# A change to a kernel

A Trainium2 kernel in Tile. Each change is traced through the code before it is run; then its result is given, and at the end why.

## The inputs

From the reference program:

~~~python
D_MODEL = 1024
BATCH = 1
SEQ = 128
DEPTH = 1
DEC_BATCH = 1
DEC_SEQ = 512
PAST_LEN = 128
GRID_W = 64
FFT_GROUPS = 4
FFT_GC = 128
FFT_W = FFT_GROUPS * FFT_GC
SGU_GROUPS = 4
SGU_GC = 128
SGU_W = SGU_GROUPS * SGU_GC
SGU_CHUNK = 128
GLA_H = 4
GLA_DK = 128
GLA_DV = 256
GLA_LR = 16
GLA_GATE_NORM = 16.0
GLA_CHUNK = 64
D_FF = 2816
N_BRANCH = 3
N_ADA = 6
LN_EPS = 1e-5
SPLITS = [FFT_W, SGU_W, SGU_W, GLA_H * GLA_DK, GLA_H * GLA_DK, GLA_H * GLA_DV, GLA_H * GLA_DV, 2 * GLA_LR, N_BRANCH * D_MODEL]
D_IN = sum(SPLITS)
kernel_name = "hybrid_fourier_sgu_gla_diffusion_step"
_first_inputs = setup_inputs
_narrow_inputs = setup_inputs
~~~

The reference program's inputs, by name, type and shape:

~~~text
x_prompt: float32 [1, 128, 1024]
x_sample: float32 [1, 512, 1024]
state_gla: float32 [1, 1, 2, 4, 128, 256]
c: float32 [1, 1024]
c_ctx: float32 [1024]
w_in: float32 [1, 1024, 7712]
b_merge: float32 [1, 3, 1024]
w_fft_out: float32 [1, 512, 1024]
sgu_g: float32 [1, 512]
sgu_ws: float32 [1, 4, 128, 128]
sgu_b: float32 [1, 4, 128]
w_sgu_out: float32 [1, 512, 1024]
gla_w2: float32 [1, 2, 16, 512]
gla_b: float32 [1, 2, 512]
gla_norm_g: float32 [1, 256]
w_gla_out: float32 [1, 1024, 1024]
w_o: float32 [1, 1024, 1024]
ln1_g: float32 [1, 1024]
ln1_b: float32 [1, 1024]
w_ada: float32 [1, 1024, 6144]
b_ada: float32 [1, 6144]
w_up: float32 [1, 1024, 5632]
w_dw: float32 [1, 3, 3, 2816]
b_dw: float32 [1, 2816]
w_down: float32 [1, 2816, 1024]
ln2_g: float32 [1, 1024]
ln2_b: float32 [1, 1024]
~~~

## The kernel

This version passes the check below. Parts that the changes do not touch are left out, as marked.

~~~python
import math
from contextlib import ExitStack
import numpy as np
import concourse.bass as bass
import concourse.tile as tile
from concourse import mybir
from concourse._compat import with_exitstack
F32 = mybir.dt.float32
F32R = mybir.dt.float32r
I32 = mybir.dt.int32
U32 = mybir.dt.uint32
AF = mybir.ActivationFunctionType
ALU = mybir.AluOpType
PSUM = bass.MemoryType.PSUM
P = 128
D = 1024
KT = D // P
TP = 128
TS = 512
T = TP + TS
NT = T // P
H = 4
DK = 128
DV = 256
LR = 16
CH = 64
DFF = 2816
NF = DFF // P
PARTS = [range(0, 6), range(6, 14), range(14, 22)]
N_CHUNKS = 152
VL = DV + 2 * LR
LAG = 11
AHEAD = 2
N3 = 1, 1, 0
U21 = 3
WARM = 36
HOOK = 2, 7
FFT_FILL = 8, 2
MANUAL3 = {mybir.EngineType.PE, mybir.EngineType.DVE, mybir.EngineType.Activation}
GRID_W = 64
GRID_H = TS // GRID_W
NFQ = 258
EPS = 1e-5
ALPHA = 2.0 ** 0.25
MAGIC = float(0x5F3759DF - 0x400000 - 0x40000000)
HALVES = ((0, 320), (320, 320))
TILES = ((0, 384), (384, 256))
C_A, C_U, C_SV, C_Q, C_K, C_V, C_R, C_LR, C_GM = 0, 512, 1024, 1536, 2048, 2560, 3584, 4608, 4640
PB_ADA, PB_MERGE, PB_GLAB, PB_GNORM, PB_SGUG, PB_BDW, PB_WDW = 0, 32, 56, 64, 66, 70, 92
N_PAR = PB_WDW + 9 * NF
CI_ID, CI_MF, CI_MB, CI_S2 = 0, 128, 256, 384
CI_SB = CI_S2 + 2 * KT
N_CST = CI_SB + 256
def pack_weights(w, plan):
    out = np.zeros((N_CHUNKS, P, 1024), np.float32)
    for n, s in enumerate(plan):
        if s[0] == "vl":
            for i, k in enumerate(range(3 * s[1], min(3 * s[1] + 3, KT))):
                rows = slice(k * P, (k + 1) * P)
                out[n, :, i * VL:i * VL + DV] = w["w_in"][rows, C_V:C_V + DV]
                out[n, :, i * VL + DV:(i + 1) * VL] = w["w_in"][rows, C_LR:C_LR + 2 * LR]
        elif s[0] == "w2":
            for r in range(3):
                for d in range(2):
                    out[n, r * 32 + d * LR:r * 32 + (d + 1) * LR, d * 512:(d + 1) * 512] = w["gla_w2"][d]
        elif s[0] == "cm":
# ... lines 67 to 87 left out
        for nh in range(2):
# ... lines 89 to 92 left out
def pack_params(w):
    def cols(v):
        v = v.reshape(-1)
        return v.reshape(v.size // P, P).T
    ba = w["b_ada"].reshape(6, D)
    gb = w["gla_b"].reshape(2, H, DK)
    return np.concatenate(
        [cols(ba[1]), cols(ba[0]), cols(ba[4]), cols(ba[3]), cols(w["b_merge"]), cols(gb),
         cols(w["gla_norm_g"]), cols(w["sgu_g"]), cols(w["b_dw"]), cols(w["w_dw"])],
        axis=1,
    )
def const_tables():
# ... lines 105 to 107 left out
    same = (m // CH) == (l // CH)
# ... lines 109 to 117 left out
    cs = np.concatenate([np.cos(a), np.sin(a)], axis=1)
    pr = np.concatenate([np.cos(a), -np.sin(a)], axis=1) / math.sqrt(TP * P)
    t = np.arange(TS)
    f = np.arange(NFQ)
# ... lines 122 to 125 left out
    f32 = np.float32
    return c, np.concatenate([cs, pr], axis=1).astype(f32), tk.astype(f32)
@with_exitstack
def layer_kernel(ctx, tc, wst, wada, par, cst, ftab, ttab, cond, x, state, sgub, wst_t, rows, bg, y, snew):
    nc = tc.nc
    V, A, PE = nc.vector, nc.scalar, nc.tensor
    plan = {}
    names = {"n": 0}
    def nm(s):
        names["n"] += 1
        return f"{s}_{names['n']}"
    cp = ctx.enter_context(tc.tile_pool(name="cp", bufs=1))
    strm = ctx.enter_context(tc.tile_pool(name="strm", bufs=2))
    hp = ctx.enter_context(tc.tile_pool(name="hp", bufs=16))
    gop = ctx.enter_context(tc.tile_pool(name="gop", bufs=16))
    mp = ctx.enter_context(tc.tile_pool(name="mp", bufs=8))
    pps = ctx.enter_context(tc.tile_pool(name="pps", bufs=2, space=PSUM))
    p1s = ctx.enter_context(tc.tile_pool(name="p1s", bufs=4, space=PSUM))
    def ppt(s="pp"):
        return pps.tile([P, 2, 512], F32, tag="pp", name=nm(s))
    def p1t(s="p1"):
        return p1s.tile([P, 512], F32, tag="p1", name=nm(s))
    def ht():
        return hp.tile([P, T], F32R, tag="h", name=nm("h"))
    def got(dt=F32R):
        return gop.tile([P, T], dt, tag="go", name=nm("go"))
    def mt():
        return mp.tile([P, T], F32, tag="m", name=nm("m"))
    def pv(pp):
        return pp[:, :, 0:320]
    def tv(t):
        return t.rearrange("p (a b) -> p a b", a=2)
    def low(out, src, hi):
        V.tensor_tensor(out, src, hi.bitcast(F32), op=ALU.subtract)
    def raw_chunk(src):
        r = strm.tile([P, 1024], F32, tag="raw", name=nm("raw"))
        nc.sync.dma_start(out=r, in_=src)
        return r
    def ada_chunk(pool, i):
        r = pool.tile([P, 4 * NFQ], F32, tag="rawa", bufs=2, name=nm("rawa"))
        nc.sync.dma_start(out=r[:, 0:1024], in_=wada[i])
        return r
    def raw_weights(*spec):
        i = plan.setdefault(spec, len(plan))
        return raw_chunk(wst[i])
    def chunk(*spec):
        return split(raw_weights(*spec))
    def split(r):
        wh = strm.tile([P, 1024], F32R, tag="wh", bufs=4, name=nm("wh"))
        wl = strm.tile([P, 1024], F32R, tag="wl", bufs=4, name=nm("wl"))
        A.copy(wh, r)
        low(wl, r, wh)
        return wh, wl
    def mm3(out, l, r, start, stop):
        PE.matmul(out, lhsT=l[0], rhs=r[0], start=start, stop=False)
        PE.matmul(out, lhsT=l[0], rhs=r[1], start=False, stop=False)
        PE.matmul(out, lhsT=l[1], rhs=r[0], start=False, stop=stop)
    def sl(pair, s):
        return pair[0][:, s], pair[1][:, s]
    def proj_cm(pp, w, acts, off=0):
        for _ in proj_steps(pp, w, acts, off):
            pass
    def proj_steps(pp, w, acts, off=0):
        n = len(acts)
        for o, (g0, gn) in zip((pp[:, 0], pp[:, 1]), HALVES):
            for k in range(n):
                mm3(o[:, 0:gn], sl(w, slice(off + k * P, off + (k + 1) * P)),
                    sl(acts[k], slice(g0, g0 + gn)), k == 0, k == n - 1)
                yield
    def proj_step(banks, w, acts, k):
        for o, (g0, gn) in zip(banks, HALVES):
            mm3(o[:, 0:gn], sl(w, slice(k * P, (k + 1) * P)), sl(acts[k], slice(g0, g0 + gn)),
                k == 0, k == KT - 1)
    def newton_steps(pool, var, n, pre, scale=1.0):
        hv = pool.tile([P, n], F32, tag=pre + "hv", name=nm(pre + "hv"))
        yy = pool.tile([P, n], F32, tag=pre + "y", name=nm(pre + "y"))
        tt = pool.tile([P, n], F32, tag=pre + "t", name=nm(pre + "t"))
# ... lines 203 to 218 left out
    def newton(pool, var, n, pre, scale=1.0):
        yy, steps = newton_steps(pool, var, n, pre, scale)
        for _ in steps:
            pass
        return yy
    def weave(*streams):
        streams = [iter(s_) for s_ in streams]
        while streams:
            for s_ in list(streams):
                try:
                    f = next(s_)
                except StopIteration:
                    streams.remove(s_)
                    continue
                if f is not None:
                    f()
    def stats(pool, src, pre):
        n = src.shape[1] // 512
        st = pool.tile([P, n, 6], F32, tag=pre + "st", name=nm(pre + "st"))
        mv = pool.tile([P, 2], F32, tag=pre + "mv", name=nm(pre + "mv"))
        for i in range(n):
            V.bn_stats(st[:, i, :], src[:, i * 512:(i + 1) * 512])
        V.bn_aggr(mv, st.rearrange("p a b -> p (a b)"))
        return mv[:, 0:1], newton(pool, mv[:, 1:2], 1, pre)
    def bc(ap, n):
        return ap.to_broadcast(list(ap.shape[:-1]) + [n])
    cs_t = cp.tile([P, CI_SB], F32, name="cst")
    par_t = cp.tile([P, N_PAR], F32, name="par")
# ... lines 247 to 249 left out
    half = cp.tile([P, 26], F32, name="half")
    mod = cp.tile([P, 2, KT, 4], F32, name="mod")
    sel16 = cs_t[:, CI_S2:CI_S2 + 2 * KT]
    csil_w = cp.tile([P, KT, 46], F32, name="csil")
    csil = csil_w[:, :, 14:46]
    Tz = [cp.tile([P, P], F32, name=f"tz{i}") for i in range(2)]
    Uz = [cp.tile([P, P], F32, name=f"uz{i}") for i in range(2)]
    def pcol(base, i):
        return par_t[:, base + i:base + i + 1]
    def ada_cm(pool, which, js, raws, pa):
        n = len(js)
        def step(j):
            e, r_ = js.index(j), raws(j)
            for i in range(2):
                for g in range(4):
                    r = 2 * g + i
                    PE.matmul(pa[32 * g:32 * g + 32, 0:256], lhsT=csil_w[:, r, 14 - 2 * e:46 - 2 * e],
                              rhs=r_[r // 4][:, (r % 4) * 256:(r % 4 + 1) * 256],
                              start=(e == 0 and i == 0), stop=(e == n - 1 and i == 1))
            if e == n - 1:
                part = pool.tile([P, 256], F32, tag="adap", bufs=1, name=nm("adap"))
                A.copy(part, pa[:, 0:256])
                return part
        def spread(part):
            pb = [pa[:, 256 + 16 * i:256 + 16 * i + 2 * n] for i in range(2)]
            for i in range(2):
                PE.matmul(pb[i], lhsT=part[:, i * P:(i + 1) * P], rhs=sel16[:, 0:2 * n], start=True, stop=True)
            for i in range(2):
                b0 = PB_ADA + 16 * which + 8 * i + js[0]
                o = mod[:, which, js[0]:js[0] + n, 2 * i:2 * i + 2]
                V.tensor_tensor(o, pb[i].rearrange("p (j c) -> p j c", c=2),
                                par_t[:, b0:b0 + n].rearrange("p (j c) -> p j c", c=1).to_broadcast([P, n, 2]),
                                op=ALU.add)
                if i == 0:
                    V.tensor_scalar(o, o, 1.0, None, op0=ALU.add)
        return step, spread
    def ada_row(pool, out, which, n0):
        pas, parts = {}, {}
        def products(nh, c, r):
            for i in range(2):
                for g in range(4):
                    PE.matmul(pas[nh][32 * g:32 * g + 32, c], lhsT=csil[:, 2 * g + i, :], rhs=r[g][i],
                              start=(i == 0), stop=(i == 1))
        def half(nh):
            pas[nh] = p1t("adar")
            products(nh, slice(0, 512), [ada_pair(n0 + nh * 4 + g) for g in range(4)])
        def quarter(nh, q, pool):
            if q == 0:
                pas[nh] = p1t("adar")
            c = slice(q * 256, (q + 1) * 256)
            r = pool.tile([P, 4, 2, 256], F32, tag="rawq", name=nm("rawq"))
            src = wada[n0 + nh * 4:n0 + nh * 4 + 4].rearrange("g p (i c) -> p g i c", i=2)
            for g in range(4):
                nc.sync.dma_start(out=r[:, g], in_=src[:, g, :, c])
            products(nh, c, [[r[:, g, i] for i in range(2)] for g in range(4)])
        def take(nh):
            parts[nh] = pool.tile([P, 512], F32, tag="adar", bufs=2, name=nm("adar"))
            if nh:
                V.tensor_copy(parts[nh], pas[nh])
            else:
                A.copy(parts[nh], pas[nh])
        def finish(nh):
            part = parts[nh]
            brow = pool.tile([2, 512], F32, tag="brow", bufs=1, name=nm("brow"))
            nc.sync.dma_start(out=brow, in_=bg[which, nh * 512:(nh + 1) * 512].partition_broadcast(2))
            hi = pool.tile([P, 512], F32R, tag="adah", bufs=1, name=nm("adah"))
            lo = pool.tile([P, 512], F32R, tag="adal", bufs=1, name=nm("adal"))
            V.tensor_tensor(part[0:2, :], part[0:2, :], brow, op=ALU.add)
            A.copy(hi, part)
            low(lo, part, hi)
            for cd in range(2):
                pb = p1t("adab")
                PE.matmul(pb, lhsT=selb[:, cd * P:(cd + 1) * P], rhs=hi, start=True, stop=False)
                PE.matmul(pb, lhsT=selb[:, cd * P:(cd + 1) * P], rhs=lo, start=False, stop=True)
                A.copy(out[:, cd, nh * 512:(nh + 1) * 512], pb)
        return half, quarter, take, finish
    def ada_pair(i):
        pair = [mt()[:, 0:512] for _ in range(2)]
        for e, r in enumerate(pair):
            nc.sync.dma_start(out=r, in_=wada[i, :, e * 512:(e + 1) * 512])
        return pair
    def norm_stats(pool, a, sums, junk, pre):
        nmu = pool.tile([P, 1], F32, tag=pre + "nmu", name=nm(pre + "nmu"))
        ssq = pool.tile([P, 1], F32, tag=pre + "ssq", name=nm(pre + "ssq"))
        if len(sums) == 2:
            V.tensor_scalar(nmu, sums[0], sums[1], -1.0 / D, op0=ALU.add, op1=ALU.mult)
        else:
            V.tensor_scalar(nmu, sums[0], -1.0 / D, None, op0=ALU.mult)
        A.activation(junk, a, AF.Square, bias=nmu, accum_out=ssq)
        return nmu, newton(pool, ssq, 1, pre, 1.0 / D)
    def modulate(hi, tmp, src, which, k, cd, eng):
        sc = mod[:, which, k, cd:cd + 1]
        sh = mod[:, which, k, 2 + cd:3 + cd]
        A.activation(hi, src, AF.Identity, bias=sh, scale=sc)
        if eng is A:
            A.activation(tmp, src, AF.Identity, bias=sh, scale=sc)
        else:
            V.tensor_scalar(tmp, src, sc, sh, op0=ALU.mult, op1=ALU.add)
    A.preload_act_table_set("natural_log_exp_and_others")
    first = {}
    with tc.tile_pool(name="p0", bufs=1, reuse_waits="tile") as p0:
        xa = p0.tile([P, NT, D], F32, name="xa")
        cc = p0.tile([P, KT, 2], F32, name="cc")
        ce = p0.tile([P, KT, 2], F32, name="ce")
        zero = p0.tile([P, P], mybir.dt.bfloat16, name="zero")
        raws = {}
        def load_ada(k):
            for i in range(2):
                r = p0.tile([P, 1024], F32, tag="wa", bufs=6, name=nm("wa"))
                nc.sync.dma_start(out=r, in_=wada[2 * k + i])
                raws[k, i] = r
        def load_first(name, spec):
            r = raw_weights(*spec)
            wh = strm.tile([P, 1024], F32R, tag="wh", bufs=4, name=nm("wh"))
            wl = strm.tile([P, 1024], F32R, tag="wl", bufs=4, name=nm("wl"))
            first[name] = wh, wl
            fill[name] = r
# ... lines 367 to 388 left out
        def col(tag, n=1):
            return p0.tile([P, n], F32, name=nm(tag))
        def fill_h(name):
            A.copy(first[name][0], fill[name])
        def fill_l(name):
            low(first[name][1], fill[name], first[name][0])
        def turn_x(t):
            pp = ppt("xT")
            flat = pp.rearrange("p a b -> p (a b)")
            for k in range(KT):
                PE.transpose(flat[:, k * P:(k + 1) * P], xa[:, t, k * P:(k + 1) * P], ident)
            return flat
        def turn_halves(t):
            out = [p1t("xT"), p1t("xT")]
            for k in range(KT):
                PE.transpose(out[k // 4][:, (k % 4) * P:(k % 4 + 1) * P], xa[:, t, k * P:(k + 1) * P], ident)
            return out
        def warm(o, n):
            for _ in range(n):
                PE.matmul(o[:, 0:P], lhsT=zero, rhs=zero, start=True, stop=True)
        def make_h(k):
            tmp = p0.tile([P, T], F32, tag="htmp", bufs=2, name=nm("htmp"))
            hi, lo = ht(), ht()
            c = slice(k * P, (k + 1) * P)
            modulate(hi[:, 0:TP], tmp[:, 0:TP], xa[:, 0, c], 0, k, 0, V)
            v4 = lambda a: a[:, TP:].rearrange("p (t n) -> p t n", n=P)
            modulate(v4(hi), v4(tmp), xa[:, 1:NT, c], 0, k, 1, V)
            low(lo, tmp, hi)
            h.append((hi, lo))
        def bn(t):
            st = p0.tile([P, 2, 6], F32, name=nm("st"))
            mv = col("mv", 2)
            ops = [lambda i=i: V.bn_stats(st[:, i, :], xa[:, t, i * 512:(i + 1) * 512]) for i in range(2)]
            return mv, ops + [lambda: V.bn_aggr(mv, st.rearrange("p a b -> p (a b)"))]
        def sums(t):
            s_ = col("sum")
            junk = p0.tile([P, D], mybir.dt.bfloat16, tag="junk", bufs=1, name=nm("junk"))
            A.activation(junk, xa[:, t, :], AF.Identity, accum_out=s_)
            return s_, col("nmu"), col("var")
        def squares(t, s_, nmu, var):
            V.tensor_scalar(nmu, s_, -1.0 / (32 * D), None, op0=ALU.mult)
            junk = p0.tile([P, D], mybir.dt.bfloat16, tag="junk", bufs=1, name=nm("junk"))
            A.activation(junk, xa[:, t, :], AF.Square, bias=nmu, scale=1.0 / 32, accum_out=var)
        def apply_v(t, mu, rs):
            V.tensor_scalar(xa[:, t, :], xa[:, t, :], mu, rs, op0=ALU.subtract, op1=ALU.mult)
        def apply_a(t, nmu, rs):
            V.tensor_scalar(nmu, nmu, 32.0, rs, op0=ALU.mult, op1=ALU.mult)
            A.activation(xa[:, t, :], xa[:, t, :], AF.Identity, bias=nmu, scale=rs)
        def ada_two(k, pa):
            return ada_cm(p0, 0, range(k, k + 2), lambda j: [raws[j, i] for i in range(2)], pa)
        with tc.manual_schedule(engines=MANUAL3):
            V.memset(zero, 0.0)
            V.memset(csil_w, 0.0)
# ... lines 442 to 450 left out
            r0, st = newton_steps(p0, mv0[:, 1:2], 1, "s0")
            weave(st, [lambda: V.tensor_scalar(ce, ce, 1.0, None, op0=ALU.add), lambda: V.reciprocal(ce, ce),
                       lambda: V.tensor_tensor(csil[:, :, 0:2], cc, ce, op=ALU.mult), None, None, None,
                       lambda: squares(1, *s1)])
            apply_v(0, mv0[:, 0:1], r0)
            t0 = turn_x(0)
# ... lines 457 to 461 left out
            mv4, ops = bn(4)
            weave(st1, st2, [None, lambda: squares(3, *s3)] + ops)
            apply_a(1, s1[1], r1)
            A.copy(xa[:, 0, :], t0)
            warm(wm, 72)
            r3, st3 = newton_steps(p0, s3[2], 1, "s3")
            r4, st4 = newton_steps(p0, mv4[:, 1:2], 1, "s4")
            weave([lambda: apply_v(2, mv2[:, 0:1], r2)], st3, st4)
            t2 = turn_halves(2)
            t1 = turn_x(1)
# ... lines 472 to 480 left out
            fill_h("vl0")
            part = ada(1)
            t3 = turn_x(3)
            fill_l("vl0")
            spread(part)
            A.copy(xa[:, 3, :], t3)
            warm(wm, WARM)
# ... lines 488 to 491 left out
            def v_step(k):
                w, c = first[f"vl{k // 3}"], k % 3 * VL
                for t in range(NT):
                    mm3(vb[t][:, 0:VL], sl(h[k], slice(t * P, (t + 1) * P)), sl(w, slice(c, c + VL)),
                        k == 0, k == KT - 1)
            def q_step(k):
                proj_step((qb[:, 0], qb[:, 1]), first["q"], h, k)
            def refill(name):
                fill_h(name)
                fill_l(name)
# ... lines 502 to 505 left out
            ada(2)
            part = ada(3)
            q_step(0)
            for k in range(1, KT):
                if k in (1, 3, 5):
                    spread(part)
                if k + 1 < KT:
                    make_h(k + 1)
# ... lines 514 to 518 left out
                if k < 5:
                    part = ada(k + 3)
                q_step(k)
                if k == 5:
# ... lines 523 to 533 left out
                elif k == 6:
                    wk0 = chunk("cm", "w_in", C_K)
    m, opened = [], {}
    fill = []
    def more(n):
        while n and fill:
            try:
                next(fill[0])
                n -= 1
            except StopIteration:
                fill.pop(0)
    def run(g):
        for _ in g:
            pass
    def gate_steps(branch, j, pool=None):
        w = chunk("cm", "w_in", C_GM + branch * D + j * P)
        pp = ppt("gm")
        yield from proj_steps(pp, w, h)
        g = pool.tile([P, T], F32, tag="gate", bufs=3, name=nm("gate")) if pool else mt()
        A.activation(tv(g), pv(pp), AF.Tanh, bias=half[:, branch * 8 + j:branch * 8 + j + 1], scale=0.5)
        opened[branch, j] = g
    def gate(pool, branch, j):
        if (branch, j) not in opened:
            run(gate_steps(branch, j, pool))
        return opened.pop((branch, j))
    oT = []
    with tc.tile_pool(name="pg", bufs=1, reuse_waits="tile") as pg:
        def tmp_t():
            return pg.tile([P, T], F32, tag="tmp", bufs=3, name=nm("tmp"))
        def c10(t):
            return t.rearrange("p (c l) -> p c l", l=CH)
        def c5(t):
            return t.rearrange("p (s c l) -> p s c l", c=2, l=CH)
        G, qs, ks, vs, sils, prep = {}, {}, {}, {}, {}, {}
        def gate_chain(hd, d):
# ... lines 569 to 573 left out
            c0 = hd * DK
            for z, (g0, gn) in zip(zs, HALVES):
                PE.matmul(z[:, 0:gn], lhsT=w2[d][0:96, c0:c0 + DK], rhs=lrs[0:96, g0:g0 + gn],
                          start=True, stop=True)
            yield
            bias = pcol(PB_GLAB, d * H + hd)
            e, lmin, g_ = tmp_t(), tmp_t(), got(F32)
            views = [(z[:, 0:gn], e[:, g0:g0 + gn], lmin[:, g0:g0 + gn]) for z, (g0, gn) in zip(zs, HALVES)]
            if d and not hd:
                views = [(pv(zp), tv(e), tv(lmin))]
            for z, e_, l_ in views:
# ... lines 585 to 597 left out
        def gates(hd, dirs=range(2)):
            for d in dirs:
                run(gate_chain(hd, d))
        def scaled(hd, which, banks):
            s_, store = ((DK ** -0.5, qs), (1.0, ks))[which]
            dst = pg.tile([P, T], F32, tag="qk"[which], bufs=2, name=nm("qk"))
            store[hd] = dst
            if isinstance(banks, tuple):
                for o, (g0, gn) in zip(banks, HALVES):
                    A.mul(dst[:, g0:g0 + gn], o[:, 0:gn], s_)
            else:
                A.mul(tv(dst), pv(banks), s_)
        def proj_qk(hd, which, w=None):
            if w is None:
                w = chunk("cm", "w_in", (C_Q, C_K)[which] + hd * DK)
            pp = ppt("qkp")
            yield from proj_steps(pp, w, h)
            scaled(hd, which, pp)
        def keep_v(t, o, copy):
            vt = pg.tile([P, DV], F32, tag=f"v{t}", bufs=2, name=nm("v"))
            copy(vt, o)
            return vt
        wvs, early = {}, {}
        def proj_v(hd, ts):
            if hd not in vs:
                wv = [early.pop(("v", hd, k0), None) or chunk("tm", "w_in", C_V + hd * DV, DV, k0)
                      for k0 in (0, 4)]
                wvs[hd] = [sl(wv[kk // 4], slice((kk % 4) * DV, (kk % 4 + 1) * DV)) for kk in range(KT)]
# ... lines 626 to 634 left out
        def proj_r(hd, i):
            w = early.pop(("r", hd, i), None) or chunk("cm", "w_in", C_R + hd * DV + i * P)
            pp = ppt("rp")
            yield from proj_steps(pp, w, h)
            sr = pg.tile([P, T], F32, tag="silr", bufs=2, name=nm("silr"))
            A.activation(tv(sr), pv(pp), AF.Tanh, scale=0.5)
            V.scalar_tensor_tensor(tv(sr), tv(sr), 1.0, pv(pp), op0=ALU.add, op1=ALU.mult)
            sils[hd, i] = sr
        def prepare_steps(hd):
            q, k = qs.pop(hd), ks.pop(hd)
            qx = pg.tile([P, NT, 6, CH], F32, tag="qx", name=nm("qx"))
# ... lines 646 to 648 left out
            for d in range(2):
                last = c10(g_[d])[:, :, CH - 1:CH] if d == 0 else c10(g_[d])[:, :, 0:1]
                dl.append(tmp_t())
                de.append(pg.tile([P, 2 * NT, 1], F32, tag="dec", bufs=4, name=nm("dec")))
# ... lines 653 to 665 left out
            for d in range(2):
                d2 = pg.tile([P, NT, 1], F32, tag="dec2", bufs=4, name=nm("dec2"))
# ... lines 668 to 682 left out
        def prepare(hd):
            run(prepare_steps(hd))
        os2 = {}
        def attend(hd, hooks=()):
# ... lines 687 to 689 left out
            S = [{}, {}]
            for d in range(2):
                s0 = pg.tile([P, DV], F32, tag=f"S{d}{1 if d == 0 else 4}", name=nm("S"))
# ... lines 693 to 695 left out
            def turn(s):
                p1 = p1t("kdTp")
                for d in range(2):
                    PE.transpose(p1[:, d * P:(d + 1) * P], kds[d][:, s * P:(s + 1) * P], ident)
                kdT[s] = pg.tile([P, 256], F32, tag="kdT", bufs=4, name=nm("kdT"))
                A.copy(kdT[s], p1[:, 0:256])
            def advance(d, s):
                p1 = p1t("dS")
                PE.matmul(p1[:, 0:DV], lhsT=kdT[s][:, d * P:(d + 1) * P], rhs=v[s], start=True, stop=True)
                if s == 0:
                    so = pg.tile([P, DV], F32, tag="jk", bufs=1, name=nm("so"))
                    A.copy(so, p1[:, 0:DV])
                    nc.sync.dma_start(out=snew[d, hd], in_=so)
                else:
                    n = s + 1 if d == 0 else s - 1
                    sn = pg.tile([P, DV], F32, tag=f"S{d}{n}", name=nm("S"))
                    V.scalar_tensor_tensor(sn, S[d][s], dec2[d][:, s], p1[:, 0:DV], op0=ALU.mult, op1=ALU.add)
                    S[d][n] = sn
            ats = {}
            def scores(s):
# ... lines 716 to 725 left out
                at = pg.tile([P, P], F32, tag="at", bufs=2, name=nm("at"))
                V.tensor_tensor(at, tz, uz, op=ALU.add)
                ats[s] = at
            ms = pg.tile([P, NT], F32, tag="ms", bufs=2, name=nm("ms"))
            os_ = {}
            def output(s):
                po = p1t("op")
                PE.matmul(po[:, 0:DV], lhsT=ats[s], rhs=v[s], start=True, stop=(s == 0))
                if s:
                    PE.matmul(po[:, 0:DV], lhsT=qx[:, s, 0:2, :], rhs=S[0][s], start=False, stop=False)
                    PE.matmul(po[:, 0:DV], lhsT=qx[:, s, 4:6, :], rhs=S[1][s], start=False, stop=True)
                ot = pg.tile([P, DV], F32, tag=f"o{s}", name=nm("o"))
                V.tensor_copy(ot, po[:, 0:DV])
                jk = pg.tile([P, DV], F32, tag="jk", bufs=1, name=nm("jk"))
                A.activation(jk, po[:, 0:DV], AF.Square, scale=1.0 / 16, accum_out=ms[:, s:s + 1])
                os_[s] = ot
            def go(*ops):
                for f, *a_ in ops:
                    f(*a_)
                more(1)
                hooks["n"] = hooks.get("n", 0) + 1
                if hooks["n"] in hooks:
                    gates(*hooks[hooks["n"]])
                    more(1)
# ... lines 750 to 768 left out
        def finish(hd):
            os_, ms = os2.pop(hd)
            rs = newton(pg, ms, NT, "go")
            for s in range(NT):
                V.tensor_scalar(os_[s], os_[s], rs[:, s:s + 1], None, op0=ALU.mult)
            prs = [p1t("oTp") for _ in range(3)]
            for s in range(NT):
                for i in range(2):
                    o = prs[i][:, s * P:(s + 1) * P] if s < 4 else prs[2][:, i * P:(i + 1) * P]
                    PE.transpose(o, os_[s][:, i * P:(i + 1) * P], ident)
            for i in range(2):
                sr = sils.pop((hd, i))
                for o, c in ((prs[i], slice(0, 512)), (prs[2][:, i * P:(i + 1) * P], slice(512, T))):
                    V.scalar_tensor_tensor(sr[:, c], o, half[:, 24 + i:25 + i], sr[:, c],
                                           op0=ALU.mult, op1=ALU.mult)
                hi, lo = got(), got()
                A.copy(hi, sr)
                low(lo, sr, hi)
                oT.append((hi, lo))
        with tc.manual_schedule(engines=MANUAL3):
            lr3, lrs = got(F32), got()
            lrT = [vlast[0:96, 1, 0:512], vlast[0:96, 0, 320:448]]
# ... lines 791 to 796 left out
            for t in range(NT):
                PE.transpose(lrT[t // 4][:, t % 4 * P:(t % 4 + 1) * P], lr3[:, t * 96:(t + 1) * 96], ident)
            kb = p1t("k"), p1t("k")
            for k in range(3):
                proj_step(kb, wk0, h, k)
            for o, c in zip(lrT, (slice(0, 512), slice(512, T))):
                A.copy(lrs[0:96, c], o)
                V.tensor_tensor(lrs[32:64, c], o[32:64], lrs[32:64, c].bitcast(F32), op=ALU.subtract)
# ... lines 805 to 808 left out
            vs[0] = [v0[t] for t in range(NT)]
            wq1 = chunk("cm", "w_in", C_Q + DK)
            chains = [gate_chain(0, d) for d in range(2)]
            for k in range(3, KT):
# ... lines 813 to 815 left out
            next(chains[0])
            wk1 = chunk("cm", "w_in", C_K + DK)
            next(chains[0])
            scaled(0, 1, kb)
            next(chains[1])
            early["r", 0, 0] = chunk("cm", "w_in", C_R)
            next(chains[1])
            prep_ = prepare_steps(0)
# ... lines 824 to 826 left out
            run(prep_)
            early["r", 0, 1] = chunk("cm", "w_in", C_R + P)
            run(proj_qk(1, 1, wk1))
        for hd in range(H):
# ... lines 831 to 835 left out
            else:
                fill += [gate_steps(2, j) for j in range(3)]
            with tc.manual_schedule(engines={mybir.EngineType.PE}):
                if hd == 0:
                    more(AHEAD)
                attend(hd, {HOOK[0]: (1, (0,)), HOOK[1]: (1, (1,))} if hd == 0 else {})
                while hd == 0 and len(fill) > 3:
                    more(1)
                more(LAG)
# ... lines 845 to 855 left out
    def merge(g, pp, j):
        if len(m) <= j:
            m.append(g)
            V.scalar_tensor_tensor(tv(g), tv(g), 1.0, pv(pp), op0=ALU.add, op1=ALU.mult)
        else:
            V.scalar_tensor_tensor(tv(g), tv(g), 1.0, pv(pp), op0=ALU.add, op1=ALU.mult)
            V.tensor_tensor(m[j], m[j], g, op=ALU.add)
    with tc.tile_pool(name="pf", bufs=1, reuse_waits="tile") as pf:
        for j in range(KT):
            g = gate(None, 2, j)
            w = chunk("cm", "w_gla_out", j * P)
            pp = ppt()
            proj_cm(pp, w, oT)
            merge(g, pp, j)
        ft = pf.tile([P, 512], F32, name="ftab")
        nc.sync.dma_start(out=ft, in_=ftab)
        csh = pf.tile([P, 256], F32R, name="csh")
        csl = pf.tile([P, 256], F32R, name="csl")
# ... lines 874 to 876 left out
        for i in range(2):
            r = pf.tile([P, 4 * NFQ], F32, tag="rawa", bufs=2, name=nm("ttr"))
            nc.sync.dma_start(out=r, in_=ttab[i])
            a = pf.tile([P, 4 * NFQ], F32R, name=f"tth{i}")
            b = pf.tile([P, 4 * NFQ], F32R, name=f"ttl{i}")
            A.copy(a, r)
            low(b, r, a)
            th.append(a)
            tl.append(b)
        af = []
        mixed = {}
        def mix_in(g):
            w = chunk("cm", "w_in", C_A + g * P)
            pp = ppt("fa")
            yield from proj_steps(pp, w, h)
            ah = pf.tile([P, T], F32R, tag="ah", bufs=1, name=nm("ah"))
            al = pf.tile([P, T], F32R, tag="al", bufs=1, name=nm("al"))
            A.copy(tv(ah), pv(pp))
            low(tv(al), pv(pp), tv(ah))
            mixed[g] = ah, al
        def channel_dft(g):
            pq = {}
            for t in (1, 2, 3, 4, 0):
# ... lines 900 to 903 left out
                if t == 0:
                    pr = pf.tile([P, 256], F32, tag="pq0", bufs=1, name=nm("pq0"))
                    A.copy(pr, p1[:, 0:256])
                    pq[t] = pr
                else:
                    ph = pf.tile([P, 256], F32R, tag=f"pqh{t}", bufs=1, name=nm("pqh"))
                    pl = pf.tile([P, 256], F32R, tag=f"pql{t}", bufs=1, name=nm("pql"))
# ... lines 911 to 914 left out
        def token_dft(pq):
            aft = pf.tile([P, T], F32, tag="aft", bufs=1, name=nm("aft"))
            uv = []
            for i in range(2):
                p1 = p1t("uv")
                for t in range(4):
                    c = slice(t * NFQ, (t + 1) * NFQ)
                    mm3(p1[:, 0:NFQ], sl(pq[1 + t], slice(i * P, (i + 1) * P)), (th[i][:, c], tl[i][:, c]),
                        t == 0, t == 3)
                uv.append(p1)
            p1 = p1t("up")
            for i in range(2):
                PE.matmul(p1[:, 0:P], lhsT=pq[0][:, i * P:(i + 1) * P], rhs=ft[:, 256 + i * P:256 + (i + 1) * P],
                          start=(i == 0), stop=(i == 1))
            us = pf.tile([P, NFQ], F32, tag="us", bufs=1, name=nm("us"))
# ... lines 930 to 935 left out
            low(lo, aft, hi)
            af.append((hi, lo))
        with tc.manual_schedule(engines={mybir.EngineType.PE}):
            run(mix_in(0))
            fill += [mix_in(g) for g in range(1, 4)] + [gate_steps(0, j, pf) for j in range(2)]
            for g in range(4):
# ... lines 942 to 944 left out
                token_dft(pq)
                while g < 3 and g + 1 not in mixed:
                    more(1)
            more(100)
        w2_ = None
        for j in range(KT):
            if j == 0:
                ada, spread = ada_cm(pf, 1, range(KT), lambda j: [ada_chunk(pf, 16 + 2 * j + i) for i in range(2)],
                                     p1t("ada"))
            part = ada(j)
            if j == KT - 1:
                spread(part)
            g = gate(pf, 0, j)
            if j % 2 == 0:
                w2_ = chunk("cm2", "w_fft_out", j * P)
            pp = ppt()
            proj_cm(pp, w2_, af, off=(j % 2) * 512)
            merge(g, pp, j)
    wo = {}
    def wide(*spec):
        r = raw_weights(*spec)
        out = []
        for nh in range(2):
            c = r[:, nh * 512:(nh + 1) * 512]
            hi, lo = got()[:, 0:512], got()[:, 0:512]
            A.copy(hi, c)
            low(lo, c, hi)
            out.append((hi, lo))
        return out
    def halves(w):
        return [sl(w, slice(i * 512, (i + 1) * 512)) for i in range(2)]
    def wo_wide(kk):
        wo[kk] = wide("tm", "w_o", 0, 1024, kk)
    def wo_chunk(kk):
        wo[kk] = halves(chunk("tm", "w_o", 0, 1024, kk))
    late = ctx.enter_context(tc.tile_pool(name="late", bufs=1, reuse_waits="tile"))
    selb = late.tile([P, 256], F32R, name="selb")
    r = strm.tile([P, 1024], F32, tag="raw", name=nm("raw"))
    nc.sync.dma_start(out=r[:, 0:256], in_=cst[:, CI_SB:])
    A.copy(selb, r[:, 0:256])
    g1 = late.tile([P, 2, D], F32, tag="g12", name="g1")
    _, ada_quarter, ada_take, ada_finish = ada_row(late, g1, 0, 32)
    with tc.tile_pool(name="psg", bufs=1, reuse_waits="tile") as pq_:
        wsT = pq_.tile([P, 4, P], F32, name="wsT")
        nc.sync.dma_start(out=wsT, in_=wst_t)
        sb_bc = pq_.tile([P, 4, P], F32, name="sbbc")
        nc.sync.dma_start(out=sb_bc, in_=sgub.partition_broadcast(P))
        wv = [chunk("tm", "w_in", C_SV, 512, 2 * g) for g in range(4)]
        vn = []
        for t in range(NT):
# ... lines 995 to 999 left out
            vt = pq_.tile([P, 512], F32, tag=f"sv{t}", name=nm("sv"))
            A.activation(vt, p1, AF.Gelu_apprx_tanh)
            mu, rs = stats(pq_, vt, "sg")
            V.tensor_scalar(vt, vt, mu, rs, op0=ALU.subtract, op1=ALU.mult)
            vn.append(vt)
        pr = []
        for g in range(4):
            w = chunk("cm", "w_in", C_U + g * P)
            pp = ppt()
            proj_cm(pp, w, h)
            u = pq_.tile([P, T], F32, tag="u", bufs=2, name=nm("u"))
# ... lines 1011 to 1013 left out
            for t in range(NT):
                PE.matmul(flat[:, t * P:(t + 1) * P], lhsT=vn[t][:, g * P:(g + 1) * P], rhs=wsT[:, g, :],
                          start=True, stop=True)
            vm = pq_.tile([P, T], F32, tag="vm", bufs=2, name=nm("vm"))
# ... lines 1018 to 1024 left out
            low(lo, u, hi)
            pr.append((hi, lo))
        for j in range(KT):
            if j % 2 == 0:
# ... lines 1029 to 1033 left out
            if j % 2 == 0:
                w2_ = chunk("cm2", "w_sgu_out", j * P)
            pp = ppt()
            proj_cm(pp, w2_, pr, off=(j % 2) * 512)
            merge(g, pp, j)
            if j >= 5 and j < 7:
                wo_wide(j - 5)
    mm_ = []
    for j in range(KT):
        hi, lo = ht(), ht()
        A.mul(hi, m[j], 0.5)
        V.scalar_tensor_tensor(lo, m[j], 0.5, hi.bitcast(F32), op0=ALU.mult, op1=ALU.subtract)
        mm_.append((hi, lo))
    accp = ctx.enter_context(tc.tile_pool(name="acc", bufs=1, reuse_waits="tile"))
    acc = [accp.tile([P, D], F32, name=f"acc{t}") for t in range(NT)]
# ... lines 1049 to 1052 left out
    with tc.tile_pool(name="pl", bufs=1, reuse_waits="tile") as pl:
        lng = pl.tile([P, D], F32, name="lng")
        lnb = pl.tile([P, D], F32, name="lnb")
        nc.sync.dma_start(out=lng, in_=rows[0].partition_broadcast(P))
        nc.sync.dma_start(out=lnb, in_=rows[1].partition_broadcast(P))
        pso = {}
        def mix(t, order, part=range(KT)):
            if part[0] == 0:
                pp = ppt("wo")
                pso[t] = [pp[:, 0], pp[:, 1]]
            for n in part:
                kk = order[n]
                for nh in range(2):
                    mm3(pso[t][nh], sl(mm_[kk], slice(t * P, (t + 1) * P)), wo[kk][nh], n == 0, n == KT - 1)
        sums = {}
        def evac(t, part=range(2)):
            cd = 0 if t == 0 else 1
            if part[0] == 0:
                xt = pl.tile([P, D], F32, tag="xr", bufs=2, name=nm("xr"))
                nc.sync.dma_start(out=xt, in_=x[t * P:(t + 1) * P, :])
                sums[t] = pl.tile([P, 3], F32, tag="sums", bufs=3, name=nm("sums")), xt
            sm_, xt = sums[t]
            a = acc[t]
            for nh in part:
                c = slice(nh * 512, (nh + 1) * 512)
                V.tensor_tensor(a[:, c], pso[t][nh], g1[:, cd, c], op=ALU.mult)
                V.scalar_tensor_tensor(a[:, c], xt[:, c], ALPHA, a[:, c], op0=ALU.mult, op1=ALU.add,
                                       accum_out=sm_[:, nh:nh + 1])
        def norm(t):
            a = acc[t]
            sm_, xt = sums[t]
            nm2 = pl.tile([P, 1], F32, tag="nm2", bufs=2, name=nm("nm2"))
            for pre in ("s1", "s2"):
                nmu = pl.tile([P, 1], F32, tag=pre + "nmu", bufs=2, name=nm(pre + "nmu"))
                ssq = pl.tile([P, 1], F32, tag=pre + "ssq", bufs=2, name=nm(pre + "ssq"))
# ... lines 1088 to 1110 left out
        def turn_xn(t0, t1, ks):
            n = (t1 - t0) * P
            p1 = p1t("xT2")
            for i, k in enumerate(ks):
                for t in range(t0, t1):
                    PE.transpose(p1[:, i * n + (t - t0) * P:i * n + (t - t0 + 1) * P],
                                 xn[t][k // 4][:, (k % 4) * P:(k % 4 + 1) * P], ident)
            return {k: p1[:, i * n:(i + 1) * n] for i, k in enumerate(ks)}
        def channel(t0, t1, k, src, eng):
            n = (t1 - t0) * P
            c = slice(t0 * P, t1 * P)
            if k == len(h2):
                h2.append((got(), got()))
            tmp = pl.tile([P, 256], F32, tag="htmp", bufs=4, name=nm("htmp"))
            hi, lo = h2[k]
            modulate(hi[:, c], tmp[:, 0:n], src[k], 1, k, 0 if t0 == 0 else 1, eng)
            low(lo[:, c], tmp[:, 0:n], hi[:, c])
        def open_up(j, i):
            if j == 2:
# ... lines 1130 to 1137 left out
                return
            w = chunk("cm", "w_up", i * DFF + j * P)
            if j == 0:
                pp = ppt("up")
# ... lines 1142 to 1144 left out
        def land(j, i, gi):
            if (j, i) not in landed:
                landed[j, i] = hp.tile([P, T], F32, tag="h", name=nm("land"))
            g0, gn = TILES[gi]
            A.copy(landed[j, i][:, g0:g0 + gn], up[j, i][1][gi][:, 0:gn])
        def first_up(gi, i, ks=range(KT), js=range(2)):
            g0, gn = TILES[gi]
            for k in ks:
                for j in js:
                    w, o = up[j, i]
                    if gi == len(o):
                        o.append(p1t("up"))
                    mm3(o[gi][:, 0:gn], w[k] if j == 2 else sl(w, slice(k * P, (k + 1) * P)),
                        sl(h2[k], slice(g0, g0 + gn)), k == 0, k == KT - 1)
        g2 = late.tile([P, 2, D], F32, tag="g12", name="g2")
# ... lines 1160 to 1172 left out
        order = [4, 5, 6, 7, 0, 1, 2, 3]
        t0 = lambda k, e: channel(0, 1, k, x0, e)
        t1 = lambda k, e: channel(1, 3, k, x1, e)
        def tick(n):
            for _ in range(n):
                for g in list(back):
                    if next(g, back) is back:
                        back.remove(g)
        with tc.manual_schedule(engines=MANUAL3):
            mix(4, order, range(0, 6))
            evac(3)
# ... lines 1184 to 1214 left out
            first_up(0, 1)
            back.append(norm(4))
            tick(2)
            open_up(2, 0)
# ... lines 1219 to 1223 left out
            first_up(0, 1, range(U21), (2,))
            tick(3)
            land(2, 0, 0)
            tick(99)
            def last_channels(k):
                x3 = turn_xn(3, 5, (k, k + 1))
                for e in range(2):
                    channel(3, 5, k + e, x3, V if e else A)
            for k in range(0, KT, 2):
                last_channels(k)
                if k == 2:
                    first_up(0, 1, range(U21, KT), (2,))
                    ada_take(1)
                    land(2, 1, 0)
            first_up(1, 0, range(KT), (0,))
            first_up(1, 1, range(KT), (0,))
            for i in range(2):
                land(0, i, 1)
                land(0, i, 0)
            first_up(1, 0, range(KT), (1,))
            ada_finish(0)
            first_up(1, 1, range(KT), (1,))
            land(1, 0, 1)
            land(1, 1, 1)
            first_up(1, 0, range(KT), (2,))
            ada_finish(1)
            first_up(1, 1, range(KT), (2,))
            land(2, 0, 1)
            land(2, 1, 1)
    with tc.tile_pool(name="pu", bufs=1, reuse_waits="tile") as pu:
        lng = pu.tile([P, D], F32, name="lng2")
        lnb = pu.tile([P, D], F32, name="lnb2")
        nc.sync.dma_start(out=lng, in_=rows[2].partition_broadcast(P))
        nc.sync.dma_start(out=lnb, in_=rows[3].partition_broadcast(P))
        def expand(j):
            at = []
            for i in range(2):
                if (j, i) in landed:
                    a = landed.pop((j, i))
                else:
                    a = mt()
                    w = chunk("cm", "w_up", i * DFF + j * P)
                    pp = ppt("up")
                    proj_cm(pp, w, h2)
                    A.copy(tv(a), pv(pp))
                at.append(a)
            a, gt = at
            cv = mt()
            def tap(r, c):
                return pcol(PB_WDW, (r * 3 + c) * NF + j)
            V.tensor_scalar(cv, a, tap(1, 1), pcol(PB_BDW, j), op0=ALU.mult, op1=ALU.add)
            for c, (o0, o1, i0) in ((0, (1, TP, 0)), (2, (0, TP - 1, 1))):
                V.scalar_tensor_tensor(cv[:, o0:o1], a[:, i0:i0 + o1 - o0], tap(1, c), cv[:, o0:o1],
                                       op0=ALU.mult, op1=ALU.add)
            ag = a[:, TP:].rearrange("p (r c) -> p r c", c=GRID_W)
            cg = cv[:, TP:].rearrange("p (r c) -> p r c", c=GRID_W)
            for r in range(3):
                for c in range(3):
                    if r == 1 and c == 1:
                        continue
                    r0, r1 = max(0, 1 - r), GRID_H - max(0, r - 1)
                    c0, c1 = max(0, 1 - c), GRID_W - max(0, c - 1)
                    V.scalar_tensor_tensor(cg[:, r0:r1, c0:c1],
                                           ag[:, r0 + r - 1:r1 + r - 1, c0 + c - 1:c1 + c - 1],
                                           tap(r, c), cg[:, r0:r1, c0:c1], op0=ALU.mult, op1=ALU.add)
            A.activation(cv, cv, AF.Gelu_apprx_tanh)
            V.tensor_tensor(cv, cv, gt, op=ALU.mult)
            hi, lo = ht(), ht()
            A.copy(hi, cv)
            low(lo, cv, hi)
            return hi, lo
        def contract(pr, ws, t, c0, cn, first, accum=None):
            cd = 0 if t == 0 else 1
            p1 = p1t("dn")
            n = len(pr)
            o = c0 % 512
            for i in range(n):
                mm3(p1[:, 0:cn], sl(pr[i], slice(t * P, (t + 1) * P)), sl(ws[i // 2][i % 2], slice(o, o + cn)),
                    i == 0, i == n - 1)
            c = slice(c0, c0 + cn)
            ftmp = pu.tile([P, 512], F32, tag="ftmp", bufs=2, name=nm("ftmp"))
            V.tensor_tensor(ftmp[:, 0:cn], p1[:, 0:cn], g2[:, cd, c], op=ALU.mult)
            if accum is None:
                V.scalar_tensor_tensor(acc[t][:, c], acc[t][:, c], ALPHA if first else 1.0, ftmp[:, 0:cn],
                                       op0=ALU.mult, op1=ALU.add)
            else:
                V.scalar_tensor_tensor(acc[t][:, c], ftmp[:, 0:cn], 1.0, acc[t][:, c], op0=ALU.mult, op1=ALU.add,
                                       accum_out=accum)
        for part in PARTS[:-1]:
            pr = []
            for j in part:
                pr.append(expand(j))
            for nh in range(2):
                ws = [halves(chunk("tm", "w_down", nh * 512, 512, j)) for j in part[::2]]
                for t in range(NT):
                    contract(pr, ws, t, nh * 512, 512, part is PARTS[0])
        part = PARTS[-1]
        pr = [expand(j) for j in part]
        ws = [[halves(chunk("tm", "w_down", 0, 512, j)) for j in part[::2]],
              [wide("tm", "w_down", 512, 512, j) for j in part[::2]]]
        sums, stat = {}, {}
        def finish(t, nmu, steps):
            a = acc[t]
            halves_ = [slice(i * 512, (i + 1) * 512) for i in range(2)]
            rs, st = steps
            weave(st, [None, None] + [
                lambda c=c: V.scalar_tensor_tensor(a[:, c], a[:, c], nmu, lng[:, c], op0=ALU.add, op1=ALU.mult)
                for c in halves_])
            for c in halves_:
                V.scalar_tensor_tensor(a[:, c], a[:, c], rs, lnb[:, c], op0=ALU.mult, op1=ALU.add)
                nc.sync.dma_start(out=y[t * P:(t + 1) * P, c], in_=a[:, c])
        def last_down(t, nh):
            if t < NT - 1:
                if nh == 0:
                    sums[t] = pu.tile([P, 2], F32, tag="sums", bufs=NT, name=nm("sums"))
                sm_ = sums[t]
                contract(pr, ws[nh], t, nh * 512, 512, False, sm_[:, nh:nh + 1])
                if nh == 0:
                    return
                junk = pu.tile([P, D], mybir.dt.bfloat16, tag="junk", bufs=1, name=nm("junk"))
                nmu = pu.tile([P, 1], F32, tag="nmu", bufs=2, name=nm("nmu"))
                ssq = pu.tile([P, 1], F32, tag="ssq", bufs=2, name=nm("ssq"))
                V.tensor_scalar(nmu, sm_[:, 0:1], sm_[:, 1:2], -1.0 / D, op0=ALU.add, op1=ALU.mult)
                A.activation(junk, acc[t], AF.Square, bias=nmu, accum_out=ssq)
                finish(t, nmu, newton_steps(pu, ssq, 1, "s3", 1.0 / D))
                return
            if nh == 0:
                stat["st"] = pu.tile([P, 4, 6], F32, name="st4")
            st = stat["st"]
            for i in range(2):
                c0 = nh * 512 + i * 256
                contract(pr, ws[nh], t, c0, 256, False)
                V.bn_stats(st[:, 2 * nh + i, :], acc[t][:, c0:c0 + 256])
            if nh:
                mv = pu.tile([P, 2], F32, name="mv4")
                nmu = pu.tile([P, 1], F32, tag="nmu", bufs=2, name=nm("nmu"))
                V.bn_aggr(mv, st.rearrange("p a b -> p (a b)"))
                V.tensor_scalar(nmu, mv[:, 0:1], -1.0, None, op0=ALU.mult)
                finish(t, nmu, newton_steps(pu, mv[:, 1:2], 1, "s3"))
        for t, nh in [(0, 0), (1, 0), (0, 1), (1, 1)] + [(t, nh) for t in range(2, NT) for nh in range(2)]:
            last_down(t, nh)
    assert len(plan) == N_CHUNKS
    return list(plan)
def kernel(**inputs):
# ... lines 1368 to 1391 left out
    for name, v in ins.items():
        v = np.ascontiguousarray(v)
        arrays[f"in_{name}"] = v
        args.append(nc.dram_tensor(f"in_{name}", v.shape, mybir.dt.from_np(v.dtype), kind="ExternalInput").ap())
    args.append(nc.dram_tensor("out_y", (T, D), F32, kind="ExternalOutput").ap())
    args.append(nc.dram_tensor("out_s", (2, H, DK, DV), F32, kind="ExternalOutput").ap())
    with tile.TileContext(nc) as tc:
        plan = layer_kernel(tc, *args)
    arrays["in_wst"] = pack_weights(w, plan)
# ... lines 1401 to 1404 left out
~~~

## The check

Each version is built for the chip and then run in the instruction-level simulator with its race detector on. The run must end, and the outputs must be finite and agree with the reference within bounds. A version can fail by a data race, a semaphore race, a deadlock, NaN or inf, wrong values, a read of memory that it has not written, or a refusal by the build. The simulator fills memory that was never written with NaN and refuses most reads of bytes that still belong to an earlier tile. Tile gives a tile its slot at its first write; tiles of one tag take their slots in the order in which the code first writes them, while other ready work may be reordered; a deadlock over slots is found when the kernel is built.

## Change 1, to the kernel above

~~~diff
--- before.py
+++ after.py
@@ -33,6 +33,8 @@
 AHEAD = 2
 N3 = 1, 1, 0
 U21 = 3
+WIDE = 2
+DOWN = 2, 3
 WARM = 36
 HOOK = 2, 7
 FFT_FILL = 8, 2
@@ -157,8 +159,14 @@
         return t.rearrange("p (a b) -> p a b", a=2)
     def low(out, src, hi):
         V.tensor_tensor(out, src, hi.bitcast(F32), op=ALU.subtract)
+    extra = []
     def raw_chunk(src):
-        r = strm.tile([P, 1024], F32, tag="raw", name=nm("raw"))
+        names["raw"] = names.get("raw", 0) + 1
+        more_ = extra and names["raw"] % 3 == 2
+        if more_:
+            r = extra[0].tile([P, 1024], F32, tag="raw2", name=nm("raw"))
+        else:
+            r = strm.tile([P, 1024], F32, tag="raw", name=nm("raw"))
         nc.sync.dma_start(out=r, in_=src)
         return r
     def ada_chunk(pool, i):
@@ -1251,11 +1259,15 @@
             land(2, 0, 1)
             land(2, 1, 1)
     with tc.tile_pool(name="pu", bufs=1, reuse_waits="tile") as pu:
+        extra.append(pu)
         lng = pu.tile([P, D], F32, name="lng2")
         lnb = pu.tile([P, D], F32, name="lnb2")
         nc.sync.dma_start(out=lng, in_=rows[2].partition_broadcast(P))
         nc.sync.dma_start(out=lnb, in_=rows[3].partition_broadcast(P))
         def expand(j):
+            at = raise_(j)
+            return weigh(taps(j, at), at)
+        def raise_(j):
             at = []
             for i in range(2):
                 if (j, i) in landed:
@@ -1267,7 +1279,9 @@
                     proj_cm(pp, w, h2)
                     A.copy(tv(a), pv(pp))
                 at.append(a)
-            a, gt = at
+            return at
+        def taps(j, at):
+            a = at[0]
             cv = mt()
             def tap(r, c):
                 return pcol(PB_WDW, (r * 3 + c) * NF + j)
@@ -1286,8 +1300,10 @@
                     V.scalar_tensor_tensor(cg[:, r0:r1, c0:c1],
                                            ag[:, r0 + r - 1:r1 + r - 1, c0 + c - 1:c1 + c - 1],
                                            tap(r, c), cg[:, r0:r1, c0:c1], op0=ALU.mult, op1=ALU.add)
+            return cv
+        def weigh(cv, at):
             A.activation(cv, cv, AF.Gelu_apprx_tanh)
-            V.tensor_tensor(cv, cv, gt, op=ALU.mult)
+            V.tensor_tensor(cv, cv, at[1], op=ALU.mult)
             hi, lo = ht(), ht()
             A.copy(hi, cv)
             low(lo, cv, hi)
@@ -1309,18 +1325,34 @@
             else:
                 V.scalar_tensor_tensor(acc[t][:, c], ftmp[:, 0:cn], 1.0, acc[t][:, c], op0=ALU.mult, op1=ALU.add,
                                        accum_out=accum)
-        for part in PARTS[:-1]:
-            pr = []
-            for j in part:
-                pr.append(expand(j))
+        def down(nh, js):
+            return [halves(chunk("tm", "w_down", nh * 512, 512, j)) for j in js]
+        for part, n in zip(PARTS[:-1], DOWN):
+            pr = [expand(j) for j in part[:-1]]
+            at = raise_(part[-1])
+            ws = down(0, part[::2][:n])
+            with tc.manual_schedule(engines=MANUAL3 - {mybir.EngineType.PE}):
+                cv = taps(part[-1], at)
+                ws += down(0, part[::2][n:])
+                pr.append(weigh(cv, at))
             for nh in range(2):
-                ws = [halves(chunk("tm", "w_down", nh * 512, 512, j)) for j in part[::2]]
+                if nh:
+                    ws = down(1, part[::2])
                 for t in range(NT):
                     contract(pr, ws, t, nh * 512, 512, part is PARTS[0])
         part = PARTS[-1]
-        pr = [expand(j) for j in part]
-        ws = [[halves(chunk("tm", "w_down", 0, 512, j)) for j in part[::2]],
-              [wide("tm", "w_down", 512, 512, j) for j in part[::2]]]
+        pr = [expand(j) for j in part[:-1]]
+        at = raise_(part[-1])
+        ws = [down(0, part[:-2:2]), []]
+        with tc.manual_schedule(engines=MANUAL3 - {mybir.EngineType.PE}):
+            cv = taps(part[-1], at)
+            ws[0] += down(0, part[-2::2])
+            wides = [lambda j=j: ws[1].append(wide("tm", "w_down", 512, 512, j)) for j in part[::2]]
+            for f in wides[:WIDE]:
+                f()
+            pr.append(weigh(cv, at))
+            for f in wides[WIDE:]:
+                f()
         sums, stat = {}, {}
         def finish(t, nmu, steps):
             a = acc[t]
~~~

### Trace

1. The diff, hunk by hunk.
 - Constants `WIDE = 2` and `DOWN = 2, 3` are added.
 - `raw_chunk` counts its calls in `names["raw"]`. Once `extra` is filled, every call with count % 3 == 2 takes tag `raw2` in that pool (bufs=1, 4096 bytes a partition) instead of `raw` in `strm`.
 - `extra.append(pu)` comes first inside pool `pu`.
 - `expand` is split into `raise_`, `taps` and `weigh` (tags `m`, `h`, `pp`).
 - The first two parts load w_down through `down`. The last j's taps and gelu sit in a manual region on DVE and ACT only.
 - The last part does the same. Its four `wide` loads (tag `go`) are issued two before `weigh` and two after.

2. Space. Does `raw2` fit?
 - Shared base in bytes: hp 16 x 2560 = 40960; gop the same; mp 20480; strm 10 x 4096 = 40960. Sum 143360.
 - cp printed: 1600 + 1184 + 128 + 256 + 1472 + 2048 = 6688. late without `rawq`: 1024 + 8192 + 4096 + 2048 + 4096 = 19456. acc 20480. Base 189984.
 - pu after: lng and lnb 8192, ftmp 4096, junk 2048, raw2 4096, and about 512 of small tiles. That is 18944, for a total of 208928.
 - The Trainium skill leaves about 208 KiB usable. If `rawq` (8192) lay in `late`, pu would reach 217120. But pool `pl` stands on the same base, and its printed tiles alone are 8192 + 2 x 4096 (xr) + 4 x 1024 (htmp) = 20480, which is more than pu's 18944. With `rawq` in `late`, `pl` would stand at 218656 and the passing kernel would not build. So `rawq` is taken from the pool passed to `quarter`, and pu's peak stays below pl's printed one. A few small tiles of `newton_steps` do not alter that.

3. Names. `nm` increments `names["n"]` only, so key `"raw"` disturbs nothing. While `extra` is empty, `more_` is an empty list and false, so earlier chunks keep `strm`. The last `raw_chunk` call is inside `with ... as pu`, so no tile is taken from a closed pool.

4. `raw2` contents. The DMA writes all 1024 columns of `r`. `A.copy(wh, r)` and `low(wl, r, wh)` read it, or in `wide` two copies and two lows. With bufs=1, the next `raw2` DMA must wait for both ACT and DVE readers. `rawa` in `pf` already rotates tiles in a `reuse_waits="tile"` pool with a DMA writer and the same two readers, and Tile emits the waits. The first `raw2` overlays pl's old bytes exactly as `lng` of pu does, by a DMA behind pl's releases.

5. Plan. Do the chunk indices still match the packed data? `plan.setdefault(spec, len(plan))` gives an index at first use, and `pack_weights(w, plan)` packs by the returned list, so reordering is harmless.
 - Part range(0, 6): `part[::2]` = 0, 2, 4; n=2 gives 0, 2 and then 4.
 - Part range(6, 14): 6, 8, 10 and then 12.
 - Part range(14, 22): `part[:-2:2]` = 14, 16, 18; `part[-2::2]` = 20.
 - The `nh=1` halves give the same specs: `down(1, part[::2])` for the first two, `wide("tm","w_down",512,512,j)` for the last. The set is unchanged, so the assertion of 152 holds.

6. Indexing in `contract`. `ws[i // 2][i % 2]`: for the last part `ws[0]` is [14, 16, 18, 20]. `ws[1]` is appended 14, 16 before `weigh` and 18, 20 after. `lambda j=j` binds each j. i = 0 reads 14's first half, i = 7 reads 20's second half. `pr` has 8 pairs in j order. All are filled before `last_down` is called.

7. Split `expand`. `taps` reads `at[0]`, `weigh` multiplies by `at[1]`, the old `a, gt`. Landed tiles exist for j 0..2 only, and those still pass through `raise_`. The operations, operands and engines are the old ones, so values and legality do not move.

8. Slots of `wh`/`wl` (4 each). Could part 1 lock? `raise_(13)` takes two slots in turn. `down(0, [6, 8, 10])` then holds three, and the fourth chunk (12) inside the manual region needs the slot of `raise_(13)`'s second weight. Its readers are PE matmuls into `pp`, whose slots are freed by `A.copy(tv(a), pv(pp))`, written before the region. PE is not in the region's engine set. ACT order is copy 12 then gelu, and neither is needed by `raise_`. The graph has no cycle. After it, `down(1, ...)` waits for the nh=0 contracts, as the old loop did.

9. Slots of `go` (16). `h2` holds all sixteen, and each `wide` needs 4. Moving two wides ahead of `weigh` puts `A.copy(hi, c)` before the gelu on ACT. Does the copy need anything behind that gelu? It waits for the last reads of `h2`, which are the matmuls of `raise_(21)`, written before the region and fed by `wh` copies also before it. The first wides wait on these only. After four wides exactly 16 slots are used, and nothing takes `got()` later.

10. `raw` slots in the region. Chunk 20 and wides 14, 16, 18, 20 rotate through `raw` and `raw2`. Each DMA waits for copies and lows of an earlier chunk, which precede its own readers on ACT and DVE in program order. On DVE the order is taps, low of chunk 20, wide lows, then the multiply and low of `weigh`. Taps wait only for ACT's copy from PSUM. No back edge appears.

11. Slots of `h` (16) and `m` (8). Part 1 wants 16 `h` tiles while part 0 holds 12. Part 0's contracts, all written earlier, release them. The two tiles of `weigh` come last, as before. `raise_` and `taps` use at most three `m` tiles per j, with none carried over for long.

12. Same-engine reads. The taps chain rewrites `cv` on DVE, and gelu on ACT follows it. The skill says DVE's drain does not make a read after a write safe. `manual_schedule` already wraps such DVE chains in the passing code (`newton_steps`, `channel`), and Tile tracks these dependencies per access whatever the issue order. No raw semaphore is added. PSUM is read only in `raise_` and `contract`, unchanged.

13. Weighing. The riskiest new accesses are the `wide` copies into `go` slots ahead of the gelu. They are closed by `at = raise_(part[-1])` standing before the region with PE left free. The space for `raw2` is closed by pl's larger footprint. What remains is how the builder treats a region on DVE and ACT alone. The forecast is that the version builds and gives the same values.

Verdict before the run: it passes the check (chance of passing: 87 in 100).

### Result

The version passed the check.

## Why change 1 passed

A near version deadlocked:

~~~text
DeadlockException: Deadlock detected!
Tile wh_1594_11076 (needed by I-11078, InstTensorCopy from kernel.py::176) is waiting for a slot of tag 'wh' of pool 'strm' (bufs=4); all of that tag's slots are held by wh_1581_11051, wh_1584_11057, wh_1587_11063, wh_1590_11069.
Tile raw_1605_11205 (needed by I-11206, InstDMACopy from kernel.py::162) is waiting for a slot of tag 'raw' of pool 'strm' (bufs=2); all of that tag's slots are held by raw_1593_11074, raw_1598_11131.
If the tiles on a line above must be live at the same time, raise bufs= for their tag or give some of them another tag.
  line 1399, in kernel: with tile.TileContext(nc) as tc:
~~~

From that version to this one (the hunks that bear on the fault; 4 others are left out):

~~~diff
--- before.py
+++ after.py
@@ -1257,4 +1266,7 @@
         nc.sync.dma_start(out=lnb, in_=rows[3].partition_broadcast(P))
         def expand(j):
+            at = raise_(j)
+            return weigh(taps(j, at), at)
+        def raise_(j):
             at = []
             for i in range(2):
@@ -1268,5 +1280,7 @@
                     A.copy(tv(a), pv(pp))
                 at.append(a)
-            a, gt = at
+            return at
+        def taps(j, at):
+            a = at[0]
             cv = mt()
             def tap(r, c):
@@ -1310,17 +1326,32 @@
                 V.scalar_tensor_tensor(acc[t][:, c], ftmp[:, 0:cn], 1.0, acc[t][:, c], op0=ALU.mult, op1=ALU.add,
                                        accum_out=accum)
-        for part in PARTS[:-1]:
-            pr = []
-            for j in part:
-                pr.append(expand(j))
+        def down(nh, js):
+            return [halves(chunk("tm", "w_down", nh * 512, 512, j)) for j in js]
+        for part, n in zip(PARTS[:-1], DOWN):
+            pr = [expand(j) for j in part[:-1]]
+            at = raise_(part[-1])
+            ws = down(0, part[::2][:n])
+            with tc.manual_schedule(engines=MANUAL3 - {mybir.EngineType.PE}):
+                cv = taps(part[-1], at)
+                ws += down(0, part[::2][n:])
+                pr.append(weigh(cv, at))
             for nh in range(2):
-                ws = [halves(chunk("tm", "w_down", nh * 512, 512, j)) for j in part[::2]]
+                if nh:
+                    ws = down(1, part[::2])
                 for t in range(NT):
                     contract(pr, ws, t, nh * 512, 512, part is PARTS[0])
         part = PARTS[-1]
         pr = [expand(j) for j in part[:-1]]
-        ws = [[halves(chunk("tm", "w_down", 0, 512, j)) for j in part[::2]]]
-        pr.append(expand(part[-1]))
-        ws.append([wide("tm", "w_down", 512, 512, j) for j in part[::2]])
+        at = raise_(part[-1])
+        ws = [down(0, part[:-2:2]), []]
+        with tc.manual_schedule(engines=MANUAL3 - {mybir.EngineType.PE}):
+            cv = taps(part[-1], at)
+            ws[0] += down(0, part[-2::2])
+            wides = [lambda j=j: ws[1].append(wide("tm", "w_down", 512, 512, j)) for j in part[::2]]
+            for f in wides[:WIDE]:
+                f()
+            pr.append(weigh(cv, at))
+            for f in wides[WIDE:]:
+                f()
         sums, stat = {}, {}
         def finish(t, nmu, steps):
~~~

The easiest break was the tag `wh` (bufs=4) in the last part. `down(0, part[:-2:2])` takes three `wh` tiles and `down(0, part[-2::2])` the fourth. All four stay live until the `contract` calls have finished with them, and these can finish only once `pr` is complete. Block 21 must therefore have its w_up weights before the fourth of these is taken, and `at = raise_(part[-1])`, before both `down` calls, ensures it.

The near version built all four w_down chunks and then called `pr.append(expand(part[-1]))`. That `expand` opens `chunk("cm", "w_up", ...)`, which needs a fifth `wh`. The message shows it: `wh_1594` waits while `wh_1581`, `wh_1584`, `wh_1587` and `wh_1590` hold the tag. No slot frees until the contracts run, and they need the missing pair. The second line follows. `raw_1593` and, by the naming order, `raw_1598` are the two w_up loads of that `expand`; `raw_1605` is likely the first `wide`. The rule comes from Tile's slot allocation and from the message.

The first two parts keep the same order: `raise_`, then `down`. In part range(6, 14) four chunks are likewise held only after `raise_(13)`.

On a chip. No chip run of this version is shown, and a pass in the simulator leaves that open.

The trace in hindsight. The forecast was right. Steps 8 and 9 decided it, but partly: step 8 walks the `wh` slots only for range(6, 14), and the last part's four held `wh` tiles are never counted, though the near version locks exactly there. Step 13 calls the `go` slots the riskiest access; its closing line is the right one, but what matters is that it stands before the `down` call that takes the fourth `wh` tile. Step 10 is false in "wide lows, then the multiply and low of `weigh`": with `WIDE = 2` two wides come before `weigh` and two after. The byte sums recount correctly. The pass settles the doubts about space for `raw2` and about a region on DVE and ACT alone. Step 2 inferred where `rawq` lives, because the calls to `quarter` are left out.

To carry over. When weight loads are hoisted over a later projection of the same tag, count the tiles that stay live until the common consumer. If they fill `bufs`, every other user of the tag that the consumer needs must be written before the last of them.
